# Operand waits and product order of the tensor engine in the split-precision matmuls of the expert activation and expert output stages

A Trainium2 kernel in raw Bass, reviewed for correctness before it was run.

## The reference

~~~python
import math
import jax, jax.numpy as jnp
from jax import lax
import numpy as np
D_MODEL = 1024
BATCH = 1
SEQ = 512
DEPTH = 1
DEC_BATCH = 8
DEC_SEQ = 4
PAST_LEN = 2048
PAGE_SIZE = 128
SSD_HEADS = 8
SSD_HEAD_DIM = 64
SSD_INNER = SSD_HEADS * SSD_HEAD_DIM
SSD_GROUPS = 2
SSD_STATE = 128
SSD_CONV = 4
SSD_CHUNK = 128
CONV_DIM = SSD_INNER + 2 * SSD_GROUPS * SSD_STATE
ATT_HEADS = 8
ATT_HEAD_DIM = 64
ATT_INNER = ATT_HEADS * ATT_HEAD_DIM
IDX_HEADS = 8
IDX_DIM = 64
TOPK_MAX = 256
Q_BLOCK = 128
N_BUCKETS = 32
MAX_DISTANCE = 128
MEM_TOKENS = 256
MEM_HEADS = 4
MEM_HEAD_DIM = 128
MEM_INNER = MEM_HEADS * MEM_HEAD_DIM
PEER_HEADS = 8
PEER_KEYS = 128
PEER_EXPERTS = PEER_KEYS * PEER_KEYS
PEER_HALF = 128
PEER_QDIM = 2 * PEER_HALF
PEER_TOPK = 16
PEER_BLOCK = 128
MIX_WIDTH = SSD_INNER + ATT_INNER
IN_SPLITS = (SSD_INNER, CONV_DIM, SSD_HEADS, ATT_INNER, ATT_INNER, ATT_INNER, IDX_HEADS * IDX_DIM, IDX_DIM, IDX_HEADS)
IN_COLS = sum(IN_SPLITS)
ALPHA = (2.0 * DEPTH) ** 0.25
BETA = (8.0 * DEPTH) ** -0.25
LN_EPS = 1e-5
kernel_name = "hymba_ssd_dsa_peer_decode_step"
def layer_norm(x, g, b):
    xf = x.astype(jnp.float32)
    mu = jnp.mean(xf, axis=-1, keepdims=True)
    var = jnp.mean(jnp.square(xf - mu), axis=-1, keepdims=True)
    return ((xf - mu) * lax.rsqrt(var + LN_EPS)).astype(x.dtype) * g + b
def gated_rmsnorm(y, z, w):
    h = (y * jax.nn.silu(z)).astype(jnp.float32)
    h = h * lax.rsqrt(jnp.mean(h * h, axis=-1, keepdims=True) + LN_EPS)
    return h.astype(y.dtype) * w
def project_in(x, w_in):
    b, L, _ = x.shape
    points = [int(p) for p in np.cumsum(IN_SPLITS)[:-1]]
    z, xbc, dt_raw, q, k, v, q_idx, k_idx, w_idx = jnp.split(x @ w_in, points, axis=-1)
    q = q.reshape(b, L, ATT_HEADS, ATT_HEAD_DIM)
    k = k.reshape(b, L, ATT_HEADS, ATT_HEAD_DIM)
    v = v.reshape(b, L, ATT_HEADS, ATT_HEAD_DIM)
    q_idx = q_idx.reshape(b, L, IDX_HEADS, IDX_DIM) * (IDX_DIM ** -0.5)
    w_idx = w_idx * (IDX_HEADS ** -0.5)
    return z, xbc, dt_raw, q, k, v, q_idx, k_idx, w_idx
def causal_conv(xbc, buf, w, bias):
    L = xbc.shape[1]
    full = jnp.concatenate([buf, xbc], axis=1)
    out = full[:, 0:L] * w[0]
    for tap in range(1, SSD_CONV):
        out = out + full[:, tap:tap + L] * w[tap]
    return jax.nn.silu(out + bias), full[:, -(SSD_CONV - 1):]
def ssd_scan(x, dt, A, B, C, h0, chunk):
    b, L, H, P = x.shape
    nc = L // chunk
    rep = H // SSD_GROUPS
    B = jnp.repeat(B, rep, axis=2)
    C = jnp.repeat(C, rep, axis=2)
    xd = x * dt[..., None]
    a = (dt * A).astype(jnp.float32)
    resh = lambda t: t.reshape((b, nc, chunk) + t.shape[2:])
    xd, a, B, C = resh(xd), resh(a), resh(B), resh(C)
    a_cum = jnp.cumsum(a, axis=2)
    seg = a_cum[:, :, :, None, :] - a_cum[:, :, None, :, :]
    causal = jnp.tril(jnp.ones((chunk, chunk), dtype=bool))[None, None, :, :, None]
    decay = jnp.exp(jnp.where(causal, seg, -jnp.inf)).astype(x.dtype)
    scores = jnp.einsum('bcihn,bcjhn->bcijh', C, B)
    y_diag = jnp.einsum('bcijh,bcjhp->bcihp', scores * decay, xd)
    decay_to_end = jnp.exp(a_cum[:, :, -1:, :] - a_cum).astype(x.dtype)
    chunk_states = jnp.einsum('bcjhn,bcjh,bcjhp->bchpn', B, decay_to_end, xd)
    chunk_decay = jnp.exp(a_cum[:, :, -1, :]).astype(x.dtype)
    def step(h, inp):
        s, d = inp
        return h * d[:, :, None, None] + s, h
    h_final, h_starts = lax.scan(step, h0, (jnp.moveaxis(chunk_states, 1, 0), jnp.moveaxis(chunk_decay, 1, 0)))
    h_starts = jnp.moveaxis(h_starts, 0, 1)
    y_off = jnp.einsum('bcihn,bchpn,bcih->bcihp', C, h_starts, jnp.exp(a_cum).astype(x.dtype))
    return (y_diag + y_off).reshape(b, L, H, P), h_final
def ssd_mixer(z, xbc, dt_raw, conv_buf, h0, chunk, conv_w, conv_b, dt_bias, a_log, d_skip, norm_w):
    xbc_c, new_buf = causal_conv(xbc, conv_buf, conv_w, conv_b)
    xs, Bm, Cm = jnp.split(xbc_c, [SSD_INNER, SSD_INNER + SSD_GROUPS * SSD_STATE], axis=-1)
    b, L, _ = xs.shape
    xs = xs.reshape(b, L, SSD_HEADS, SSD_HEAD_DIM)
    Bm = Bm.reshape(b, L, SSD_GROUPS, SSD_STATE)
    Cm = Cm.reshape(b, L, SSD_GROUPS, SSD_STATE)
    dt = jax.nn.softplus(dt_raw + dt_bias)
    A = -jnp.exp(a_log)
    y, h = ssd_scan(xs, dt, A, Bm, Cm, h0, chunk)
    y = y + xs * d_skip[:, None]
    return gated_rmsnorm(y.reshape(b, L, SSD_INNER), z, norm_w), h, new_buf
def rel_bucket(dist):
    n = jnp.maximum(dist, 0)
    max_exact = N_BUCKETS // 2
    nf = jnp.maximum(n, 1).astype(jnp.float32)
    large = max_exact + (jnp.log(nf / max_exact) / math.log(MAX_DISTANCE / max_exact) * (N_BUCKETS - max_exact)).astype(jnp.int32)
    large = jnp.minimum(large, N_BUCKETS - 1)
    return jnp.where(n < max_exact, n, large)
def indexer_scores(q_idx, w_idx, k_idx):
    s = jax.nn.relu(jnp.einsum('bthd,bsd->bths', q_idx, k_idx))
    return jnp.einsum('bths,bth->bts', s, w_idx).astype(jnp.float32)
def sparse_attend(q, k_sel, v_sel, valid, bias):
    logits = jnp.einsum('bthd,btkhd->bthk', q, k_sel).astype(jnp.float32) * (ATT_HEAD_DIM ** -0.5)
    logits = logits + jnp.moveaxis(bias, -1, 2).astype(jnp.float32)
    logits = jnp.where(valid[:, :, None, :], logits, -jnp.inf)
    p = jax.nn.softmax(logits, axis=-1).astype(v_sel.dtype)
    return jnp.einsum('bthk,btkhd->bthd', p, v_sel)
def dsa_prompt(q, k, v, q_idx, w_idx, k_idx, rel_bias):
    b, S = q.shape[:2]
    topk = min(TOPK_MAX, S // 4)
    key_pos = jnp.arange(S)
    bidx = jnp.arange(b)[:, None, None]
    def block(i):
        t0 = i * Q_BLOCK
        qb = lax.dynamic_slice_in_dim(q, t0, Q_BLOCK, axis=1)
        qib = lax.dynamic_slice_in_dim(q_idx, t0, Q_BLOCK, axis=1)
        wib = lax.dynamic_slice_in_dim(w_idx, t0, Q_BLOCK, axis=1)
        pos_q = t0 + jnp.arange(Q_BLOCK)
        sc = indexer_scores(qib, wib, k_idx)
        sc = jnp.where(key_pos[None, None, :] <= pos_q[None, :, None], sc, -jnp.inf)
        _, sel = lax.top_k(sc, topk)
        valid = sel <= pos_q[None, :, None]
        bias = rel_bias[rel_bucket(pos_q[None, :, None] - sel)]
        return sparse_attend(qb, k[bidx, sel], v[bidx, sel], valid, bias)
    out = lax.map(block, jnp.arange(S // Q_BLOCK))
    return jnp.moveaxis(out, 0, 1).reshape(b, S, ATT_INNER)
def dsa_sample(q, k_new, v_new, q_idx, w_idx, kidx_new, cache_k, cache_v, cache_kidx, page_table, rel_bias):
    b, T = q.shape[:2]
    past = page_table.shape[1] * PAGE_SIZE
    L = past + T
    topk = min(TOPK_MAX, L // 4)
    kidx_past = cache_kidx[page_table].reshape(b, past, IDX_DIM)
    kidx_all = jnp.concatenate([kidx_past, kidx_new], axis=1)
    pos_q = past + jnp.arange(T)
    key_pos = jnp.arange(L)
    sc = indexer_scores(q_idx, w_idx, kidx_all)
    sc = jnp.where(key_pos[None, None, :] <= pos_q[None, :, None], sc, -jnp.inf)
    _, sel = lax.top_k(sc, topk)
    valid = sel <= pos_q[None, :, None]
    bidx = jnp.arange(b)[:, None, None]
    in_past = (sel < past)[..., None, None]
    sp = jnp.minimum(sel, past - 1)
    phys = page_table[bidx, sp // PAGE_SIZE]
    off = sp % PAGE_SIZE
    sn = jnp.clip(sel - past, 0, T - 1)
    k_sel = jnp.where(in_past, cache_k[phys, off], k_new[bidx, sn])
    v_sel = jnp.where(in_past, cache_v[phys, off], v_new[bidx, sn])
    bias = rel_bias[rel_bucket(pos_q[None, :, None] - sel)]
    return sparse_attend(q, k_sel, v_sel, valid, bias).reshape(b, T, ATT_INNER)
def mem_kv(mem, w_ck, w_cv):
    b, M, _ = mem.shape
    return (mem @ w_ck).reshape(b, M, MEM_HEADS, MEM_HEAD_DIM), (mem @ w_cv).reshape(b, M, MEM_HEADS, MEM_HEAD_DIM)
def mem_attend(h, mk, mv, w_cq, w_co):
    b, L, _ = h.shape
    q = (h @ w_cq).reshape(b, L, MEM_HEADS, MEM_HEAD_DIM)
    logits = jnp.einsum('blhd,bmhd->bhlm', q, mk).astype(jnp.float32) * (MEM_HEAD_DIM ** -0.5)
    p = jax.nn.softmax(logits, axis=-1).astype(mv.dtype)
    o = jnp.einsum('bhlm,bmhd->blhd', p, mv).reshape(b, L, MEM_INNER)
    return o @ w_co
def peer(h, wq, subkeys, u, v):
    shp = h.shape
    xt = h.reshape(-1, D_MODEL)
    n = xt.shape[0]
    nb = -(-n // PEER_BLOCK)
    xt = jnp.pad(xt, ((0, nb * PEER_BLOCK - n), (0, 0))).reshape(nb, PEER_BLOCK, D_MODEL)
    def block(xb):
        q = (xb @ wq).reshape(PEER_BLOCK, PEER_HEADS, 2, PEER_HALF)
        s = jnp.einsum('thpd,hpkd->thpk', q, subkeys).astype(jnp.float32)
        s_top, i_top = lax.top_k(s, PEER_TOPK)
        cand = (s_top[:, :, 0, :, None] + s_top[:, :, 1, None, :]).reshape(PEER_BLOCK, PEER_HEADS, PEER_TOPK * PEER_TOPK)
        cand_idx = (i_top[:, :, 0, :, None] * PEER_KEYS + i_top[:, :, 1, None, :]).reshape(PEER_BLOCK, PEER_HEADS, PEER_TOPK * PEER_TOPK)
        g_s, g_i = lax.top_k(cand, PEER_TOPK)
        e = jnp.take_along_axis(cand_idx, g_i, axis=-1)
        g = jax.nn.softmax(g_s, axis=-1).astype(xb.dtype)
        act = jax.nn.gelu(jnp.einsum('thed,td->the', u[e], xb))
        return jnp.einsum('the,thed->td', g * act, v[e])
    out = lax.map(block, xt).reshape(-1, D_MODEL)[:n]
    return out.reshape(shp)
def finish_layer(x, mixed, mk, mv, w_out, ln1_g, ln1_b, w_cq, w_co, ln2_g, ln2_b, peer_wq, peer_subkeys, peer_u, peer_v, ln3_g, ln3_b):
    h = layer_norm(ALPHA * x + mixed @ w_out, ln1_g, ln1_b)
    h = layer_norm(ALPHA * h + mem_attend(h, mk, mv, w_cq, w_co), ln2_g, ln2_b)
    return layer_norm(ALPHA * h + peer(h, peer_wq, peer_subkeys, peer_u, peer_v), ln3_g, ln3_b)
def setup_inputs(seed: int = 0) -> dict:
    key = jax.random.key(seed)
    ks = jax.random.split(key, 40)
    f32 = jnp.float32
    nrm = lambda k, shape, s=1.0: s * jax.random.normal(k, shape, f32)
    n_pages = PAST_LEN // PAGE_SIZE
    n_used = DEC_BATCH * n_pages
    n_pool = (5 * n_used) // 4 + 1
    page_table = jax.random.permutation(ks[0], n_pool)[:n_used].reshape(DEC_BATCH, n_pages).astype(jnp.int32)
    dt0 = jnp.exp(jax.random.uniform(ks[1], (SSD_HEADS,), f32, math.log(1e-3), math.log(1e-1)))
    return {
        "x_prompt": nrm(ks[2], (BATCH, SEQ, D_MODEL)),
        "mem_prompt": nrm(ks[3], (BATCH, MEM_TOKENS, D_MODEL)),
        "x_sample": nrm(ks[4], (DEC_BATCH, DEC_SEQ, D_MODEL)),
        "cache_k": nrm(ks[5], (n_pool, PAGE_SIZE, ATT_HEADS, ATT_HEAD_DIM)),
        "cache_v": nrm(ks[6], (n_pool, PAGE_SIZE, ATT_HEADS, ATT_HEAD_DIM)),
        "cache_kidx": nrm(ks[7], (n_pool, PAGE_SIZE, IDX_DIM)),
        "cache_mem_k": nrm(ks[8], (DEC_BATCH, MEM_TOKENS, MEM_HEADS, MEM_HEAD_DIM)),
        "cache_mem_v": nrm(ks[9], (DEC_BATCH, MEM_TOKENS, MEM_HEADS, MEM_HEAD_DIM)),
        "state_ssm": nrm(ks[10], (DEC_BATCH, SSD_HEADS, SSD_HEAD_DIM, SSD_STATE), 0.1),
        "state_conv": nrm(ks[11], (DEC_BATCH, SSD_CONV - 1, CONV_DIM)),
        "page_table": page_table,
        "w_in": nrm(ks[12], (D_MODEL, IN_COLS), D_MODEL ** -0.5),
        "conv_w": nrm(ks[13], (SSD_CONV, CONV_DIM), SSD_CONV ** -0.5),
        "conv_b": nrm(ks[14], (CONV_DIM,), 0.01),
        "dt_bias": dt0 + jnp.log(-jnp.expm1(-dt0)),
        "a_log": jnp.log(jax.random.uniform(ks[15], (SSD_HEADS,), f32, 1.0, 16.0)),
        "d_skip": 1.0 + nrm(ks[16], (SSD_HEADS,), 0.01),
        "ssd_norm_w": 1.0 + nrm(ks[17], (SSD_INNER,), 0.01),
        "rel_bias": nrm(ks[18], (N_BUCKETS, ATT_HEADS), 0.5),
        "w_out": nrm(ks[19], (MIX_WIDTH, D_MODEL), BETA * MIX_WIDTH ** -0.5),
        "ln1_g": 1.0 + nrm(ks[20], (D_MODEL,), 0.01),
        "ln1_b": nrm(ks[21], (D_MODEL,), 0.01),
        "w_cq": nrm(ks[22], (D_MODEL, MEM_INNER), D_MODEL ** -0.5),
        "w_ck": nrm(ks[23], (D_MODEL, MEM_INNER), D_MODEL ** -0.5),
        "w_cv": nrm(ks[24], (D_MODEL, MEM_INNER), D_MODEL ** -0.5),
        "w_co": nrm(ks[25], (MEM_INNER, D_MODEL), BETA * MEM_INNER ** -0.5),
        "ln2_g": 1.0 + nrm(ks[26], (D_MODEL,), 0.01),
        "ln2_b": nrm(ks[27], (D_MODEL,), 0.01),
        "peer_wq": nrm(ks[28], (D_MODEL, PEER_HEADS * PEER_QDIM), D_MODEL ** -0.5),
        "peer_subkeys": nrm(ks[29], (PEER_HEADS, 2, PEER_KEYS, PEER_HALF), PEER_HALF ** -0.5),
        "peer_u": nrm(ks[30], (PEER_EXPERTS, D_MODEL), D_MODEL ** -0.5),
        "peer_v": nrm(ks[31], (PEER_EXPERTS, D_MODEL), BETA * PEER_HEADS ** -0.5),
        "ln3_g": 1.0 + nrm(ks[32], (D_MODEL,), 0.01),
        "ln3_b": nrm(ks[33], (D_MODEL,), 0.01),
    }
def reference(x_prompt, mem_prompt, x_sample, cache_k, cache_v, cache_kidx, cache_mem_k, cache_mem_v,
              state_ssm, state_conv, page_table, w_in, conv_w, conv_b, dt_bias, a_log, d_skip, ssd_norm_w,
              rel_bias, w_out, ln1_g, ln1_b, w_cq, w_ck, w_cv, w_co, ln2_g, ln2_b,
              peer_wq, peer_subkeys, peer_u, peer_v, ln3_g, ln3_b):
    b_p = x_prompt.shape[0]
    z, xbc, dt_raw, q, k_p, v_p, q_idx, kidx_p, w_idx = project_in(x_prompt, w_in)
    conv0 = jnp.zeros((b_p, SSD_CONV - 1, CONV_DIM), x_prompt.dtype)
    h0 = jnp.zeros((b_p, SSD_HEADS, SSD_HEAD_DIM, SSD_STATE), x_prompt.dtype)
    ssd_out, ssm_p, conv_p = ssd_mixer(z, xbc, dt_raw, conv0, h0, SSD_CHUNK, conv_w, conv_b, dt_bias, a_log, d_skip, ssd_norm_w)
    att_out = dsa_prompt(q, k_p, v_p, q_idx, w_idx, kidx_p, rel_bias)
    memk_p, memv_p = mem_kv(mem_prompt, w_ck, w_cv)
    y_prompt = finish_layer(x_prompt, jnp.concatenate([ssd_out, att_out], axis=-1), memk_p, memv_p,
                            w_out, ln1_g, ln1_b, w_cq, w_co, ln2_g, ln2_b, peer_wq, peer_subkeys, peer_u, peer_v, ln3_g, ln3_b)
    t_s = x_sample.shape[1]
    z, xbc, dt_raw, q, k_s, v_s, q_idx, kidx_s, w_idx = project_in(x_sample, w_in)
    ssd_out, ssm_s, conv_s = ssd_mixer(z, xbc, dt_raw, state_conv, state_ssm, t_s, conv_w, conv_b, dt_bias, a_log, d_skip, ssd_norm_w)
    att_out = dsa_sample(q, k_s, v_s, q_idx, w_idx, kidx_s, cache_k, cache_v, cache_kidx, page_table, rel_bias)
    y_sample = finish_layer(x_sample, jnp.concatenate([ssd_out, att_out], axis=-1), cache_mem_k, cache_mem_v,
                            w_out, ln1_g, ln1_b, w_cq, w_co, ln2_g, ln2_b, peer_wq, peer_subkeys, peer_u, peer_v, ln3_g, ln3_b)
    return (y_prompt, y_sample, k_p, v_p, kidx_p, memk_p, memv_p, ssm_p, conv_p, k_s, v_s, kidx_s, ssm_s, conv_s)
_drawn_inputs = setup_inputs
def setup_inputs(seed=0):
    import zlib
    import numpy as np
    out = dict(_drawn_inputs(seed))
    spreads = {}
    factors = {'conv_b': 3.202,
     'd_skip': 35.098,
     'ssd_norm_w': 151.983,
     'ln1_g': 62.067,
     'ln1_b': 59.095,
     'ln2_g': 49.932,
     'ln2_b': 58.642,
     'ln3_g': 164.717,
     'ln3_b': 170.594,
     'cache_k': 4.758,
     'cache_v': 3.798,
     'cache_kidx': 3.902,
     'rel_bias': 5.6}
    for name, (base, spread) in spreads.items():
        noise = np.random.default_rng([zlib.crc32(name.encode()), seed]).standard_normal(out[name].shape)
        drawn = base * np.exp(spread * noise) if base else spread * noise
        out[name] = __import__('jax').numpy.asarray(drawn.astype(out[name].dtype))
    for name, factor in factors.items():
        out[name] = (out[name] * factor).astype(out[name].dtype)
    return out
~~~

## The kernel before

This version passed the check below.

Parts that the change does not touch are left out, as marked.

~~~python
import itertools
from contextlib import ExitStack
import numpy as np
import concourse.bass as bass
from concourse import mybir
F32 = mybir.dt.float32
F32R = mybir.dt.float32r
I32 = mybir.dt.int32
U32 = mybir.dt.uint32
ALU = mybir.AluOpType
ACT = mybir.ActivationFunctionType
AX_X = mybir.AxisListType.X
P = 128
D = 1024
KD = D // P
SEQ, NB, TS = 512, 8, 4
NS = NB * TS
NT = SEQ + NS
HALF = NT // 2
NTILE = SEQ // P + 1
STILE = NTILE - 1
H, HD = 8, 64
CONV = 1024
NPAGE, PAGE = 16, 128
PAST = NPAGE * PAGE
NKEY = PAST + NS
NBUCKET = 32
KV_RING, KV_STEP = 12, 256
MH, MD, MEM = 4, 128, 256
PH, NKEYS, TOPK = 8, 128, 16
ALPHA = 2.0 ** 0.25
EPS = 1e-5
NOT_SELECTED = -1e30
NOT_CAUSAL = -2e38
PICKED = -3e38
OFF_Z, OFF_XBC, OFF_DT, OFF_Q, OFF_K, OFF_V, OFF_QI, OFF_KI, OFF_WI = (
    0, 512, 1536, 1544, 2056, 2568, 3080, 3592, 3656)
B_XBC, B_Q, B_K, B_QI, NBLK = 0, 8, 12, 16, 20
S_KI, S_DT, S_WI, NSMALL = 0, 64, 72, 80
ATT_CONST = (("w_mask", 2 * NS), ("low_new", NS), ("lowneg_new", NS), ("t_sel", TS), ("t_rows", TS),
             ("bucket_keys", 512 + NS), ("head_mask", 4 * H), ("expand_rows", 2 * P), ("out_mask", 512),
             ("t_sum", NB // 2 * TS), ("same_token", P), ("earlier_part", P))
SAME_AT = sum(n for _, n in ATT_CONST[:[n for n, _ in ATT_CONST].index("same_token")])
NSEL = 4 * NS + TS
PART = 512 + NS
VEC = {}
# ... lines 47 to 50 left out
NVEC = _at
CONSTS = 14
# ... lines 53 to 66 left out
class Ctx:
    def __init__(self, nc, A):
        self.nc, self.A = nc, A
        self.stack, self.sems = ExitStack(), []
        self.psum = self.stack.enter_context(nc.psum_tensor("psum", [P, 8, 512], F32))
# ... lines 72 to 74 left out
    def keep(self, stack, name, shape, side="left"):
        return stack.enter_context(self.nc.sbuf_tensor(name, shape, F32, side=side))
    def sem(self, name, software_dma=False):
        s = self.nc.alloc_semaphore(name)
# ... lines 79 to 81 left out
    def reset_semaphores(self):
# ... lines 83 to 93 left out
        for s in self.sems:
            self.nc.release_semaphore(s)
        self.sems = []
KIDX_SP = 4
SAMPLE_K = min(256, (PAST + TS) // 4)
ROUNDS_IN_FRONT = 13
# ... lines 100 to 110 left out
def sample_rounds(c, link, first, end):
    V = c.nc.vector
# ... lines 113 to 136 left out
def stage_front(c):
    nc, A, bank = c.nc, c.A, c.bank
    RING = 3
    NROWS = (NB + 1) * (TS + 3)
    with ExitStack() as es:
        def sb(name, shape, dt=F32):
            return es.enter_context(nc.sbuf_tensor(name, shape, dt))
# ... lines 144 to 183 left out
        NKC, HB, HT = PAST // 512, NB // 2, H * TS
# ... lines 185 to 232 left out
        with nc.Block() as block:
# ... lines 234 to 301 left out
            def _(pe):
# ... lines 303 to 345 left out
                def fold_rows(kind):
                    dst = take((kind + "sum",))
                    pe.wait_ge(f["emptied"], at[(kind, STILE)] + 1)
                    nc.tensor.matmul(dst[0:NS], c.fold[:], parts, start=True, stop=True).then_inc(f["filled"], 1)
                def bias_rows():
                    dst = take(("bias",))
# ... lines 352 to 743 left out
            def _(dve):
                V = nc.vector
# ... lines 746 to 980 left out
def stage_attention(c):
    nc, A, bank = c.nc, c.A, c.bank
    NTP = SEQ // P
    BW = 2 * P
    HT, HB = H * TS, NB // 2
    NKC = PAST // 512
    KS = KV_STEP
    NST = PAST // KS
    UP = KS // PAGE
    NP_NEW = NKC * 512
    stop_k = SAMPLE_K
    with ExitStack() as es:
        def sb(name, shape, dt=F32):
            return es.enter_context(nc.sbuf_tensor(name, shape, dt))
        T = sb("Tbias", [P, H, BW])
        L = sb("logits", [P, 2, SEQ])
        E = sb("probs", [P, 2, SEQ])
        PT = sb("probsT", [P, 2, NTP, P])
        mx, den, rden = sb("mx", [P, 2, H]), sb("den", [P, 2, H]), sb("rden", [P, H])
        o = sb("att", [P, 512])
        LS = sb("logitsS", [P, 2, NKEY])
# ... lines 1002 to 1014 left out
        RB = sb("RB", [TS * NBUCKET, HB, H, TS])
        Q = sb("Qblk", [P, 2, 4, HB, H, TS])
        PTS = sb("PTS", [P, NPAGE + 1, P])
# ... lines 1018 to 1041 left out
        NU = 4 * NST * HB
        with nc.Block() as block:
# ... lines 1044 to 1307 left out
            def _(dve):
                V = nc.vector
# ... lines 1310 to 1406 left out
                F = ROUNDS_IN_FRONT
# ... lines 1408 to 1424 left out
def layer_norm(c, link, r, mv, n, gb, out, pre, sqrt_done, count, done):
    V = c.nc.vector
# ... lines 1427 to 1434 left out
WQ_RING = 3
EARLY_Q = 2
def stage_mix_memory(c):
# ... lines 1438 to 1440 left out
    with ExitStack() as es:
        def sb(name, shape, dt=F32):
            return es.enter_context(nc.sbuf_tensor(name, shape, dt))
# ... lines 1444 to 1457 left out
        PT = sb("pT_mem", [P, MH, 2, P])
# ... lines 1459 to 1469 left out
        SCALE = MD ** -0.5
        def logit_bank(i, h):
            return bank[6 + h // 2][0:rows(i), (h % 2) * MEM:(h % 2 + 1) * MEM]
        with nc.Block() as block:
# ... lines 1474 to 1689 left out
            def _(act):
# ... lines 1691 to 1745 left out
                def row_parts(made, first, done):
                    act.wait_ge(made, 1)
                    for half in range(2):
                        ins = nc.scalar.activation(parts[:, half], bank[first + half][:], ACT.Copy)
                    ins.then_inc(done, 1)
                def weights_sample():
# ... lines 1752 to 1805 left out
            def _(dve):
                V = nc.vector
# ... lines 1808 to 1869 left out
NCAND = TOPK + (TOPK - 1) * 8
class Router:
# ... lines 1872 to 1880 left out
    def part(self, x, found, head, res, part):
# ... lines 1882 to 1884 left out
        if part == 0:
            self.top16(b.v16[:, 0], i16[:, i, 0], x[:, 0:NKEYS])
        elif part == 1:
            self.top16(b.v16[:, 1], i16[:, i, 1], x[:, NKEYS:2 * NKEYS])
            link(V.tensor_scalar(b.cand[:, 0:TOPK], b.v16[:, 1], b.v16[:, 0, 0:1], None, ALU.add))
            link(V.tensor_tensor(b.cand[:, TOPK:NCAND].rearrange("p (a b) -> p a b", a=TOPK - 1),
# ... lines 1891 to 1915 left out
    def rows_of(self, res, first, n, out):
        V, link, b, s = self.V, self.link, self.c.route, slice(first, first + n)
        link(V.scalar_tensor_tensor(b.idf[:, 0:n], res[:, 1, s], float(NKEYS), res[:, 0, s], ALU.mult, ALU.add))
        src = b.idf[:, 0:n]
        link(V.tensor_copy(out, src.rearrange("p (g s) -> p g s", s=GS) if n == 64 else src), self.c.ids_ready)
class RouteBuffers:
    def __init__(self, c, stack):
        def sb(name, shape, dt=F32):
            return stack.enter_context(c.nc.sbuf_tensor(name, shape, dt))
# ... lines 1925 to 1928 left out
        self.i16f, self.eq = sb("i16f", [P, BATCH, 2, TOPK]), sb("eq", [P, 2, TOPK, TOPK])
        self.res = c.vecs[:, 0:3 * PH * TOPK].rearrange("p (q n) -> p q n", q=3)
        self.idf = c.vecs[:, 3 * PH * TOPK:3 * PH * TOPK + 64]
        self.SS = sb("S_sample", [P, 2, 2 * NKEYS])
BATCH = 4
ROUTED = 7
GS = 4
NG = NKEYS // GS
GR = GS + 1
def score_programs(c, room):
    nc, A, bank = c.nc, c.A, c.bank
    NJ = 2 * PH
    RING = WQ_RING
    S, hH, hL = c.S, c.hH, c.hL
    sizes = (RING * KD * P, NJ * NKEYS, 2 * NT, 2 * ROUTED * NKEYS)
    ends = list(itertools.accumulate(sizes))
    part = [room[:, end - n:end] for n, end in zip(sizes, ends)]
    wq = c.wq
    sk = part[1].rearrange("p (j n) -> p j n", j=NJ)
    qp = part[2].rearrange("p (i n) -> p i n", i=2)
    S0 = part[3]
    SS = c.route.SS
    sk_in, q_mm, q_ev = c.sem("sk_in"), c.sem("rq_mm"), c.sem("rq_ev")
    wq_in = c.wq_in
    s_mm, s_ev = c.sem("rs_mm"), c.sem("rs_ev")
    c.s_ev = s_ev
    h_split, d_own = c.sem("h_split"), c.sem("score_dve")
    u, uH, uL = c.u, c.uH, c.uL
    def pool_scores(pool):
        for k in range(2):
            gather_u(c, pool, k)
    def sp_scores(sp):
        for j in range(NJ):
            if j >= RING:
                sp.wait_ge(q_mm, j - RING + 1)
                sp.dma_start(wq[:, j % RING], A["wq_blk"][j]).then_inc(wq_in[j % RING], 16)
            if j == 1:
                sp.dma_start(sk[:], A["subkeysT"]).then_inc(sk_in, 16)
        for q in range(1, 4):
            sp.dma_start(c.h[q * NS:(q + 1) * NS, STILE], c.h[0:NS, STILE]).then_inc(c.h_rep, 16)
        for n in range(RAW):
            sp.dma_start(u[:, n], A["uT"][n]).then_inc(c.u_in[n], 16)
    def pe_scores(pe):
        def scores(j):
            pe.wait_ge(q_ev, j + 1)
            if j == 0:
                pe.wait_ge(sk_in, 16)
            if j >= 2:
                pe.wait_ge(s_ev, 2 * (j - 1))
            quarter = slice(j // 2 % 4 * NS, (j // 2 % 4 + 1) * NS)
            for t in range(NTILE):
                dst = bank[4 + j % 2][:, t * P:(t + 1) * P] if t < STILE else bank[6 + j % 2][quarter, 0:P]
                ins = nc.tensor.matmul(dst, qp[:, j % 2, cols(t)], sk[:, j], start=True, stop=True)
            ins.then_inc(s_mm, 1)
        for j in range(NJ):
# ... lines 1984 to 1995 left out
    def act_scores(act):
        def scores(j):
            act.wait_ge(s_mm, j + 1)
            if j == 2 * ROUTED:
                act.wait_ge(h_split, 2 * KD)
            quarter = slice(j // 2 % 4 * NS, (j // 2 % 4 + 1) * NS)
            dst, i = (S0, j) if j < 2 * ROUTED else (c.S0_last, j - 2 * ROUTED)
            nc.scalar.activation(dst[:, i * NKEYS:(i + 1) * NKEYS], bank[4 + j % 2][:, 0:P], ACT.Copy)
            nc.scalar.activation(SS[quarter, j // 8, (j % 2) * NKEYS:(j % 2 + 1) * NKEYS],
                                 bank[6 + j % 2][quarter, 0:P], ACT.Copy).then_inc(s_ev, 1)
            nc.scalar.activation(S[:, :, j * NKEYS:(j + 1) * NKEYS],
                                 bank[4 + j % 2][:, P:STILE * P].rearrange("p (t n) -> p t n", t=STILE - 1),
                                 ACT.Copy).then_inc(s_ev, 1)
        for j in range(NJ):
# ... lines 2010 to 2016 left out
            for n in (0,) if j == NJ - 2 else range(1, AHEAD) if j == NJ - 1 else ():
                act.wait_ge(c.u_in[n], 16)
                nc.scalar.activation(uH[:, n], u[:, n], ACT.Copy).then_inc(c.u_hi, 1)
        scores(NJ - 1)
    def dve_scores(dve):
        V = nc.vector
        for k in range(KD):
            V.tensor_copy(hH[:, k], c.hT[:, k, P:SEQ]).then_inc(h_split, 1)
            dve.wait_ge(h_split, 2 * k + 1)
            V.tensor_tensor(hL[:, k], c.hT[:, k, P:SEQ], hH[:, k].bitcast(F32), ALU.subtract).then_inc(h_split, 1)
        dve.wait_ge(h_split, 2 * KD)
        b = c.route
        router = Router(c, dve, Link(dve, d_own))
        for h in range(ROUTED):
            dve.wait_ge(s_ev, 4 * (h + 1))
            keys = slice(h * 2 * NKEYS, (h + 1) * 2 * NKEYS)
            for i in range(3):
                router.part(S0[:, keys], b.first, h, c.res0, i)
# ... lines 2035 to 2054 left out
TB = 32
NTB = (SEQ - P) // TB
ND = SEQ - P
GCOL = GS * ND
UNIT = 4
U_STEP = 4
TSTEP = P // (UNIT * U_STEP)
LEAD = 4
STEP_COLS = ((2,) * 7 + (1,), (9, 4, 4, 4, 4, 3, 4, 3), (9, 5, 4, 4, 5, 4, 4, 5), (9, 3, 3, 2, 3, 3, 2, 3))
STEP_DOTS = ((0, 0, 1, 1, 1, 2, 2, 2), (13, 4, 3, 3, 3, 3, 4, 3), (8,) + (5,) * 7, (7, 6, 7, 8, 7, 7, 8, 8))
TAIL_DOTS = (3, 3, 3, 2, 2, 1)
RAW = 3
RU = 4
AHEAD = 3
RH = 4
RB = 3
RG = 5
PUNIT = P // UNIT
GATE_LEAD = 2
RA = 3
BY_DVE = UNIT // 2
STORES = 4
ACTS_BEHIND = 5
GATES_BEHIND = 7
NDOT = NG * GR
def at(r, step, base):
    return base if r is None else r * step + base
def dot_at(k):
    return (k // GS, k % GS) if k < NG * GS else (k - NG * GS, GS)
# ... lines 2084 to 2091 left out
def low_u(c, dve, n):
    dve.wait_ge(c.u_hi, n + 1)
    if n >= RU:
        dve.wait_ge(c.u_mm, n - RU + 1)
    c.nc.vector.tensor_tensor(c.uL[:, n % RU], c.u[:, n % RAW], c.uH[:, n % RU].bitcast(F32),
                              ALU.subtract).then_inc(c.u_split, 1)
def stage_activate(c):
    nc, A, bank = c.nc, c.A, c.bank
    S, hH, hL = c.S, c.hH, c.hL
    with ExitStack() as es:
        def sb(name, shape, dt=F32):
            return es.enter_context(nc.sbuf_tensor(name, shape, dt))
        u, uH, uL = c.u, c.uH, c.uL
        u_in, u_hi, u_split = c.u_in, c.u_hi, c.u_split
        a = c.acts
        slot_ij = c.bcol[:].rearrange("p b n -> p (b n)").rearrange("p (u q t) -> p u q t", u=PUNIT, q=2)
# ... lines 2108 to 2111 left out
        G = c.G[:].rearrange("p (a j t) -> p a j t", a=2, t=TB)
# ... lines 2113 to 2118 left out
        BUNIT = TB // UNIT
        NUNIT = ND // UNIT
# ... lines 2121 to 2125 left out
        def steps(columns, dot, tile_pre, gates_out, late_picks, tile_gates, slots_in, hots, unit, route, flush):
# ... lines 2127 to 2167 left out
            tile_pre(STILE)
            for i, more in enumerate(TAIL_DOTS):
                columns(n)
                n += 1
# ... lines 2172 to 2184 left out
        with nc.Block() as block:
            @block.sync
            def _(sp):
                sp_scores(sp)
                def columns(n):
                    if n >= RAW:
                        sp.wait_ge(u_split, n - RAW + 1)
                        sp.dma_start(u[:, n % RAW], A["uT"][n]).then_inc(u_in[n % RAW], 16)
                    if n >= ACTS_BEHIND:
# ... lines 2194 to 2215 left out
                for i in range(STORES):
                    store_gates(NTB - 1, i)
                for n in range(NKEYS - ACTS_BEHIND, NKEYS):
                    store_acts(n)
                for i in range(2):
# ... lines 2221 to 2231 left out
            def _(act):
                act_scores(act)
                def high_u(n):
                    act.wait_ge(u_in[n % RAW], 16 * (n // RAW) + 16)
                    if n >= RU:
                        act.wait_ge(u_mm, n - RU + 1)
                    nc.scalar.activation(uH[:, n % RU], u[:, n % RAW], ACT.Copy).then_inc(u_hi, 1)
                def columns(n):
                    if n + AHEAD < NKEYS:
                        high_u(n + AHEAD)
                    act.wait_ge(u_mm, n + 1)
# ... lines 2243 to 2294 left out
            def _(dve):
                dve_scores(dve)
                V = nc.vector
# ... lines 2298 to 2337 left out
                def scores_of(t, h):
                    return c.S0_last if t == 0 else S[:, t - 1, h * 2 * NKEYS:(h + 1) * 2 * NKEYS]
                def rest_of_first(i):
                    if i < 3:
                        router.part(scores_of(0, ROUTED), b.first, ROUTED, c.res0, i)
                    elif i == 3:
                        router.convert(b.first, BATCH)
                    elif i < 8:
                        router.pick(i, c.res0)
                    else:
                        router.rows_of(c.res0, 64, 64, c.ids[:, NG // 2:NG, 0:GS])
                def rest_of_second(i):
                    if i < 3:
                        router.part(scores_of(1, ROUTED), b.second, ROUTED, b.res, i)
                    elif i == 3:
                        router.convert(b.second, BATCH)
                    else:
                        router.pick(i, b.res)
                def rest_of_sample(i):
                    if i < 3:
                        router.part(b.SS[:, 1], b.sample, 1, c.resS, i)
                    elif i == 3:
                        router.convert(b.sample, 2)
                    elif i < 6:
                        router.pick(i - 4, c.resS)
                    elif i == 6:
                        router.rows_of(c.resS, 0, 2 * TOPK, c.ids[:, :, GS])
                def route(p, st, i):
                    if p == 0:
                        slot = st * U_STEP + i
                        for k in range(slot * 17 // 32, (slot + 1) * 17 // 32):
                            rest_of_first(k) if k < 9 else rest_of_second(k - 9)
                    elif p == STILE - 1:
                        rest_of_sample(st * U_STEP + i)
                    else:
                        if st == 0 and i == 2:
                            dve.wait_ge(res_mm, p)
                        if i < 3:
                            router.part(scores_of(p + 1, st), b.first, st, b.res, i)
                        elif st % BATCH == BATCH - 1:
                            router.convert(b.first, BATCH)
                        elif st >= BATCH:
                            router.pick(st - BATCH, b.res)
                        if st == PH - 1 and i == 2:
                            router.pick(BATCH - 1, b.res)
                def columns(n):
                    if n >= AHEAD + 3:
                        low_u(c, dve, n)
                steps(columns, dot, tile_pre, nothing, late_picks, tile_gates, nothing, hots, nothing, route, nothing)
                dve.wait_ge(c.dot_done, NDOT)
                dve.wait_ge(res_ready, STILE + 1)
            @block.tensor
            def _(pe):
                pe_scores(pe)
                def columns(n):
                    if n == 2:
                        pe.wait_ge(c.s_ev, 4 * PH)
                    pe.wait_ge(u_split, n + 1)
                    if n >= 4:
                        pe.wait_ge(u_act, n - 3)
                    parts = [(w, x, d) for d in range(KD) for w, x in ((uH, hH), (uH, hL), (uL, hH))]
                    for m, (w, x, d) in enumerate(parts):
                        ins = nc.tensor.matmul(column[n % 4][:, 0:ND], w[:, n % RU, d], x[:, d], start=m == 0,
                                               stop=m == len(parts) - 1)
                    ins.then_inc(u_mm, 1)
                def slots_in(p):
                    pe.wait_ge(res_ready, p + 1)
                    for q in range(3):
                        ins = nc.tensor.transpose(bank[5][:, q * P:(q + 1) * P], b.res[:, q], c.ident[:])
                    ins.then_inc(res_mm, 1)
                def unit(p, st, i):
                    n = unit_of(p, st, i)
                    pe.wait_ge(gated, n + 1)
                    if n >= RB:
                        pe.wait_ge(g_ev, n - RB + 1)
                    for q in range(UNIT):
                        ins = nc.tensor.matmul(bank[2 + n % RB].rearrange("p (j t) -> p t j", t=UNIT)[:, q],
                                               hot[:, n % RH, q], hot[:, n % RH, UNIT + q], start=True, stop=True)
                    ins.then_inc(g_mm, 1)
                steps(columns, nothing, nothing, nothing, nothing, nothing, slots_in, nothing, unit, nothing, nothing)
FINAL = (0, 1, STILE, 2, 3)
SHARED = 2
def stage_experts(c):
    nc, A, bank = c.nc, c.A, c.bank
    with ExitStack() as es:
        def sb(name, shape, dt=F32):
            return es.enter_context(nc.sbuf_tensor(name, shape, dt))
        vH, vL = sb("vH", [P, GS, D], F32R), sb("vL", [P, GS, D], F32R)
        v_rest, G_rest, a_rest = sb("v_rest", [P, GS - 2, D]), sb("G_rest", [P, GCOL]), sb("a_rest", [P, GS, ND])
        v = c.v_raw + [v_rest[:, j] for j in range(GS - 2)]
        G, a = [c.G_group[0], G_rest[:]], [c.a_group[0], a_rest[:]]
        wf = sb("wf", [P, 2, ND])
        wH, wL = sb("wH", [P, GS, ND], F32R), sb("wL", [P, GS, ND], F32R)
        vg = sb("v_gather", [P, GR, D])
        idx = sb("idx_now", [P, 2, GR], U32)
# ... lines 2433 to 2441 left out
        vg_in = [c.sem(f"vg_in{s}", True) for s in range(GR)]
        w_done, v_split, w_full, w_hi = c.sem("w_done"), c.sem("v_split"), c.sem("w_full"), c.sem("w_hi")
        v_hi, v_mm = c.sem("v_hi"), c.sem("v_mm")
        idx_now, idx_seen = c.sem("idx_now"), c.sem("idx_seen")
        gelu_done, acc0, accS, w_taken = c.sem("gelu_done"), c.sem("acc_first"), c.sem("acc_sample"), c.sem("w_taken")
# ... lines 2447 to 2455 left out
        with nc.Block() as block:
            @block.sync
            def _(sp):
                for j in range(2, GS):
                    sp.dma_start(v[j], A["v_rows"][j]).then_inc(v_in[j], 16)
                for i in range(RA):
                    sp.wait_ge(c.a_stored[i], 16 * len(range(i, NKEYS, RA)))
                def body(r, b):
                    if r is None and b == 0:
                        return
                    g, p = at(r, 2, b), b % 2
                    sp.wait_ge(w_done, g * GS + GS)
                    sp.dma_start(G[p], A["gates"][g] if r is None else
                                 A["gates"][bass.ds(g, 1)].rearrange("a p n -> p (a n)")).then_inc(G_in[p], 16)
                    src = A["acts"][g * GS:(g + 1) * GS] if r is None else A["acts"][bass.ds(g * GS, GS)]
                    sp.dma_start(a[p], src.rearrange("j p t -> p j t")).then_inc(G_in[p], 16)
                    for j in range(GS):
                        n = g * GS + j
                        sp.wait_ge(v_split, n + 1)
                        src = A["v_rows"][n:n + 1] if r is None else A["v_rows"][bass.ds(n, 1)]
                        sp.dma_start(v[j], src.rearrange("a p n -> p (a n)")).then_inc(v_in[j], 16)
                    if r is None and b == 1:
                        sp.dma_start(gb[:], A["ln3"].to_broadcast([P, 2, D])).then_inc(fin["gb"], 16)
                        sp.dma_start(same[:], A["att_const"][:, SAME_AT:SAME_AT + NS]).then_inc(fin["same"], 16)
                loop(sp, body)
                for i, t in enumerate(FINAL):
                    if i < SHARED:
                        sp.wait_ge(fin["out_shared"], i + 1)
# ... lines 2484 to 2489 left out
            def _(pool):
# ... lines 2491 to 2499 left out
                def body(r, b):
                    g, p = at(r, 2, b), b % 2
                    more = r is not None or b < NG - 1
                    if more:
                        src = ids[:, (g + 1) * GR:(g + 2) * GR] if r is None else ids[:, bass.ds(g * GR + GR, GR)]
                        nc.gpsimd.tensor_copy(idx[:, 1 - p], src).then_inc(idx_now, 1)
                    if more:
# ... lines 2507 to 2518 left out
                pool.wait_ge(fin["gb"], 16)
                for i, t in enumerate(FINAL[:SHARED]):
                    pool.wait_ge(fin["normed"], i + 1)
                    nc.gpsimd.tensor_tensor(out[:, t], out[:, t], gb[:, 0], ALU.mult).then_inc(fin["gain"], 1)
# ... lines 2523 to 2525 left out
            def _(act):
                def body(r, b):
                    g = at(r, 2, b)
                    for j in range(GS):
                        n = g * GS + j
                        act.wait_ge(v_in[j], g * 16 + 16)
                        act.wait_ge(v_mm, n + 1)
                        nc.scalar.activation(vH[:, j], v[j], ACT.Copy).then_inc(v_hi, 1)
                        if r is None and (b, j) == (0, 0):
                            nc.scalar.activation(gact[:], c.dot[:], ACT.Gelu_apprx_tanh).then_inc(gelu_done, 1)
                        act.wait_ge(w_full, n + 1)
                        nc.scalar.activation(wH[:, j], wf[:, j % 2], ACT.Copy).then_inc(w_hi, 1)
                loop(act, body)
                for i, t in enumerate(FINAL):
                    n, m = rows(t), st[:, min(i, SHARED)]
                    act.wait_ge(fin["pre"], i + 1)
# ... lines 2542 to 2547 left out
            def _(dve):
                V = nc.vector
                for sem, n in ((v_split, GS), (w_done, 2 * GS)):
                    dve.sem_inc(sem, n)
                def gather_weights():
# ... lines 2553 to 2560 left out
                def product(r, b, j):
                    g, p = at(r, 2, b), b % 2
                    if j == 0:
                        dve.wait_ge(G_in[p], at(r, 1, b // 2) * 32 + 32)
                    dve.wait_ge(w_done, g * GS + (j + 2 * GS - 1))
                    V.tensor_tensor(wf[:, j % 2].rearrange("p (b t) -> p b t", b=NTB),
                                    a[p][:, j].rearrange("p (b t) -> p b t", b=NTB),
                                    G[p].rearrange("p (b j t) -> p b j t", b=NTB, j=GS)[:, :, j],
                                    ALU.mult).then_inc(w_full, 1)
                def split(r, b, j):
                    n = at(r, 2, b) * GS + j
                    dve.wait_ge(v_hi, n + 1)
                    V.tensor_tensor(vL[:, j], v[j], vH[:, j].bitcast(F32), ALU.subtract).then_inc(v_split, 1)
                    dve.wait_ge(w_hi, n + 1)
                    V.tensor_tensor(wL[:, j], wf[:, j % 2], wH[:, j].bitcast(F32), ALU.subtract).then_inc(w_done, 1)
                def add(r, b, s):
                    g, p = at(r, 2, b), b % 2
# ... lines 2578 to 2582 left out
                def body(r, b):
                    g, p = at(r, 2, b), b % 2
                    first = r is None and b == 0
                    for j in range(GS):
                        product(r, b, j)
                        if j:
                            split(r, b, j - 1)
                        elif not first:
                            split(r, b - 1, GS - 1)
                        if first and j == GS - 1:
                            gather_weights()
                        if j == (GS - 1 if first else 0):
                            V.tensor_copy(wnow[:, p], gws[:, g * GR:(g + 1) * GR] if r is None else
                                          gws[:, bass.ds(g * GR, GR)]).then_inc(w_taken, 1)
                            dve.wait_ge(w_taken, g + 1)
# ... lines 2598 to 2605 left out
                def norm_shared(i, src):
# ... lines 2607 to 2609 left out
                    link(V.bn_aggr(m[:, 12:14], m[:, 0:12]))
                    link(V.tensor_scalar(m[:, 14:15], m[:, 13:14], EPS, None, ALU.add), fin["pre"])
                    dve.wait_ge(fin["sqrt"], i + 1)
                    link(V.reciprocal(m[:, 15:16], m[:, 14:15]))
                    link(V.tensor_scalar(m[:, 13:14], m[:, 12:13], m[:, 15:16], -1.0, ALU.mult, ALU.mult), fin["shift"])
                for i, t in enumerate(FINAL):
                    n = rows(t)
                    if i >= SHARED and t < STILE:
                        dve.wait_ge(fin["normed"], SHARED)
                    if t == 0:
                        dve.wait_ge(acc0, NG * GS + 1)
                    elif t < STILE:
                        dve.wait_ge(fin["tile"], t)
                    else:
                        dve.wait_ge(fin["sample"], 1)
                    for q in range(2 if 0 < t < STILE else 0):
                        cs = slice(q * 512, (q + 1) * 512)
                        link(V.scalar_tensor_tensor(resid[0:n, cs], c.h[0:n, t, cs], ALPHA, bank[2 * (t - 1) + q][0:n, :],
                                                    ALU.mult, ALU.add))
                    src = y0 if t == 0 else resid if t < STILE else c.psum[:, 6:8, :].rearrange("p q n -> p (q n)")
                    if i < SHARED:
                        norm_shared(i, src)
                    else:
                        layer_norm(c, link, src, st[:, SHARED], n, gb, out[:, t], fin["pre"], fin["sqrt"], i + 1, fin["out"])
            @block.tensor
            def _(pe):
                pe.sem_inc(v_mm, GS)
                def products(n, j, t):
                    for q in range(2):
                        for m, (w, x) in enumerate(((wH, vH), (wL, vH), (wH, vL))):
                            ins = nc.tensor.matmul(
                                bank[2 * t + q], w[:, j, t * P:(t + 1) * P], x[:, j, q * 512:(q + 1) * 512],
                                start=n == 0 and m == 0, stop=n == NKEYS - 1 and m == 2)
                    return ins
                def body(r, b):
                    g = at(r, 2, b)
                    if r is None and g == NG - 1:
                        for t in range(STILE - 1):
                            for j in range(GS):
                                if t == 0:
                                    pe.wait_ge(w_done, g * GS + j + 1 + 2 * GS)
                                    pe.wait_ge(v_split, g * GS + j + 1 + GS)
                                ins = products(g * GS + j, j, t)
                            ins.then_inc(fin["tile"], 1)
                            if t == 0:
                                pe.wait_ge(accS, NG + 1)
                                pe.wait_ge(fin["same"], 16)
                                for q in range(2):
                                    ins = nc.tensor.matmul(bank[6 + q][0:NS, :], same[:],
                                                           yS[:, q * 512:(q + 1) * 512], start=True, stop=True)
                                ins.then_inc(fin["sample"], 1)
                        return
                    for j in range(GS):
                        n = g * GS + j
                        pe.wait_ge(w_done, n + 1 + 2 * GS)
                        pe.wait_ge(v_split, n + 1 + GS)
                        for t in range(STILE - 1):
                            ins = products(n if r is None else -1, j, t)
                        ins.then_inc(v_mm, 1)
                loop(pe, body)
def build(nc, A, upto=99, dump=None):
    c = Ctx(nc, A)
    with c.stack, ExitStack() as right:
        c.ident = c.keep(c.stack, "ident", [P, P])
        c.iota = c.keep(c.stack, "iota", [P, P])
        c.tri = c.keep(c.stack, "tri", [P, P])
        c.low = c.keep(c.stack, "low", [P, P])
        c.lowneg = c.keep(c.stack, "lowneg", [P, P])
        c.ones = c.keep(c.stack, "ones", [P, P])
        c.triS = c.keep(c.stack, "triS", [NS, NS])
        c.lowS = c.keep(c.stack, "lowS", [NS, NS])
        c.lowSneg = c.keep(c.stack, "lowSneg", [NS, NS])
        c.onesS = c.keep(c.stack, "onesS", [NS, NS])
        c.bsel = c.keep(c.stack, "bsel", [NS, NB])
        c.bcol = c.keep(c.stack, "bcol", [P, NB, NS])
        c.vecs = c.keep(c.stack, "vecs", [P, NVEC])
        c.fold = c.keep(c.stack, "fold", [P, NS])
        c.const = {"ident": c.ident, "iota": c.iota, "tri": c.tri, "low": c.low, "lowneg": c.lowneg, "ones": c.ones, "triS": c.triS, "lowS": c.lowS, "lowSneg": c.lowSneg, "onesS": c.onesS, "bsel": c.bsel, "bcol": c.bcol}
        memory = ExitStack()
        c.stack.enter_context(memory)
        c.mkT, c.mv = c.keep(memory, "mkT", [P, MH, MEM]), c.keep(memory, "mv_rows", [P, 2, 512])
        with ExitStack() as mid:
            c.mixedT = c.keep(mid, "mixedT", [P, KD, NT])
            with ExitStack() as att:
                c.qT = c.keep(att, "qT", [P, 4, NT])
# ... lines 2695 to 2703 left out
                c.bias_rows = nc.dram_tensor("bias_rows", [P, H * 3 * P], F32, kind="Internal").ap()
                c.ptab = att.enter_context(nc.sbuf_tensor("ptab", [1, NB * NPAGE], I32))
# ... lines 2706 to 2729 left out
        c.ids, c.dot = c.stack.enter_context(nc.sbuf_tensor("gather_ids", [P, NG, GR], U32)), c.keep(c.stack, "dots", [P, NG, GR])
        c.ids_ready, c.dot_done, c.h_rep = c.sem("ids_ready"), c.sem("dot_done"), c.sem("h_rep")
        if dump and upto <= 6:
            return dump(c)
        c.S = c.keep(c.stack, "S", [P, STILE - 1, 2 * PH * NKEYS])
        c.acts = c.keep(c.stack, "acts", [P, RA, ND])
        c.G_group, c.a_group = [c.S[:, 0, 0:GCOL]], [c.S[:, 1, 0:GCOL].rearrange("p (j t) -> p j t", j=GS)]
        c.v_raw = [c.S[:, 2, j * D:(j + 1) * D] for j in range(2)]
        c.v_in, c.G_in = [c.sem(f"v_in{i}") for i in range(GS)], [c.sem(f"G_in{i}") for i in range(2)]
        c.u_in, c.a_stored = [c.sem(f"u_in{i}") for i in range(RAW)], [c.sem(f"a_stored{i}") for i in range(RA)]
        c.u_hi, c.u_split = c.sem("u_hi"), c.sem("u_split")
        with ExitStack() as routed:
            c.route = RouteBuffers(c, routed)
            c.hH = routed.enter_context(nc.sbuf_tensor("hH", [P, KD, ND], F32R))
            c.hL = routed.enter_context(nc.sbuf_tensor("hL", [P, KD, ND], F32R))
            c.S0_last = c.hT[:].rearrange("p k n -> p (k n)")[:, KD * NT - 2 * NKEYS:KD * NT]
            c.ug = c.keep(routed, "u_gather", [P, RG, D])
            c.ug_in = [c.sem(f"ug_in{i}", True) for i in range(RG)]
            c.u = c.keep(routed, "u_raw", [P, RAW, KD, P])
            c.uH, c.uL = (routed.enter_context(nc.sbuf_tensor(n, [P, RU, KD, P], F32R)) for n in ("uH", "uL"))
# ... lines 2750 to 2752 left out
def shape_constants():
# ... lines 2754 to 2786 left out
    k["expand_rows"] = np.tile(np.stack([(np.arange(NS)[:, None] == ((g * half + b4) * TS + t)[None, :])
                                         for g in range(2)], 1).astype(f), (4, 1, 1))
    k["low_new"] = np.tile(k["k_lowS"], (4, 1))
    k["lowneg_new"] = np.tile(k["k_lowSneg"], (4, 1))
# ... lines 2791 to 2796 left out
    k["out_mask"] = np.tile((hh[:, None] == (np.arange(512) // HD)[None, :]).astype(f), (half, 1))
    k["t_sum"] = ((b4 * TS + t)[:, None] == np.arange(half * TS)[None, :]).astype(f)
    k["t_sel"] = (np.arange(P)[:, None] % TS == np.arange(TS)[None, :]).astype(f)
    k["w_mask"] = ((np.arange(2)[None, :, None] * half + b4[:, None, None]) * TS + t[:, None, None]
                   == np.arange(NS)[None, None, :]).astype(f)
# ... lines 2802 to 2806 left out
def layouts(x):
# ... lines 2808 to 2816 left out
    out = {
# ... lines 2818 to 2830 left out
        "rel_bias_rows": np.tile(x["rel_bias"], (TS, 1)),
# ... lines 2832 to 2843 left out
        "wq_blk": chunks(x["peer_wq"]).reshape(P, KD, 2 * PH, P).transpose(2, 0, 1, 3),
        "subkeysT": x["peer_subkeys"].reshape(2 * PH, NKEYS, P).transpose(2, 0, 1),
        "uT": x["peer_u"].reshape(NKEYS, NKEYS, KD, P).transpose(1, 3, 2, 0),
        "u_rows": x["peer_u"].reshape(NKEYS, NKEYS, D).transpose(1, 0, 2),
        "v_rows": x["peer_v"].reshape(NKEYS, NKEYS, D).transpose(1, 0, 2),
    }
    out.update(shape_constants())
    return {n: c(a) for n, a in out.items()}
OUTPUTS = {
# ... lines 2853 to 2856 left out
SHAPES = {
# ... lines 2858 to 2862 left out
def kernel(**inputs):
# ... lines 2864 to 2867 left out
    for name, a in layouts({k: np.asarray(v) for k, v in inputs.items()}).items():
        arrays[f"in_{name}"] = a
        A[name] = nc.dram_tensor(f"in_{name}", a.shape, mybir.dt.from_np(a.dtype), kind="ExternalInput").ap()
    for name, shape in OUTPUTS.items():
        A[name] = nc.dram_tensor(f"out_{name}", shape, F32, kind="ExternalOutput").ap()
    A["gates"] = nc.dram_tensor("gate_table", [NG, P, GCOL], F32, kind="Internal").ap()
    A["acts"] = nc.dram_tensor("activation_table", [NKEYS, P, ND], F32, kind="Internal").ap()
# ... lines 2875 to 2878 left out
~~~

## The change

Both expert stages form a near-fp32 product from three F32R products: high by high, high by low, and low by high. The tensor engine used to wait for both halves of its operands before starting any of the three. In the activation stage the new order issues the products that read `uH` first and delays the wait for `uL` until the first matmul that reads it; in the expert stage, the last group apart, it issues the product of the two high halves first and delays the wait for each low half until the first matmul that reads it. The rounding on ScalarE and the subtraction on VectorE can then overlap with matmul work.

~~~diff
--- before.py
+++ after.py
@@ -1952,8 +1952,9 @@
     wq_in = c.wq_in
     s_mm, s_ev = c.sem("rs_mm"), c.sem("rs_ev")
     c.s_ev = s_ev
     h_split, d_own = c.sem("h_split"), c.sem("score_dve")
+    c.h_split = h_split
     u, uH, uL = c.u, c.uH, c.uL
     def pool_scores(pool):
         for k in range(2):
             gather_u(c, pool, k)
@@ -2391,13 +2392,17 @@
                 pe_scores(pe)
                 def columns(n):
                     if n == 2:
                         pe.wait_ge(c.s_ev, 4 * PH)
-                    pe.wait_ge(u_split, n + 1)
+                    pe.wait_ge(u_hi, n + 1)
+                    if n == 0:
+                        pe.wait_ge(c.h_split, 2 * KD)
                     if n >= 4:
                         pe.wait_ge(u_act, n - 3)
-                    parts = [(w, x, d) for d in range(KD) for w, x in ((uH, hH), (uH, hL), (uL, hH))]
+                    parts = [(uH, x, d) for d in range(KD) for x in (hH, hL)] + [(uL, hH, d) for d in range(KD)]
                     for m, (w, x, d) in enumerate(parts):
+                        if m == 2 * KD:
+                            pe.wait_ge(u_split, n + 1)
                         ins = nc.tensor.matmul(column[n % 4][:, 0:ND], w[:, n % RU, d], x[:, d], start=m == 0,
                                                stop=m == len(parts) - 1)
                     ins.then_inc(u_mm, 1)
                 def slots_in(p):
@@ -2633,14 +2638,14 @@
                         layer_norm(c, link, src, st[:, SHARED], n, gb, out[:, t], fin["pre"], fin["sqrt"], i + 1, fin["out"])
             @block.tensor
             def _(pe):
                 pe.sem_inc(v_mm, GS)
-                def products(n, j, t):
+                def products(n, j, t, m):
+                    w, x = ((wH, vH), (wH, vL), (wL, vH))[m]
                     for q in range(2):
-                        for m, (w, x) in enumerate(((wH, vH), (wL, vH), (wH, vL))):
-                            ins = nc.tensor.matmul(
-                                bank[2 * t + q], w[:, j, t * P:(t + 1) * P], x[:, j, q * 512:(q + 1) * 512],
-                                start=n == 0 and m == 0, stop=n == NKEYS - 1 and m == 2)
+                        ins = nc.tensor.matmul(
+                            bank[2 * t + q], w[:, j, t * P:(t + 1) * P], x[:, j, q * 512:(q + 1) * 512],
+                            start=n == 0 and m == 0, stop=n == NKEYS - 1 and m == 2)
                     return ins
                 def body(r, b):
                     g = at(r, 2, b)
                     if r is None and g == NG - 1:
@@ -2648,9 +2653,10 @@
                             for j in range(GS):
                                 if t == 0:
                                     pe.wait_ge(w_done, g * GS + j + 1 + 2 * GS)
                                     pe.wait_ge(v_split, g * GS + j + 1 + GS)
-                                ins = products(g * GS + j, j, t)
+                                for m in range(3):
+                                    ins = products(g * GS + j, j, t, m)
                             ins.then_inc(fin["tile"], 1)
                             if t == 0:
                                 pe.wait_ge(accS, NG + 1)
                                 pe.wait_ge(fin["same"], 16)
@@ -2660,12 +2666,18 @@
                                 ins.then_inc(fin["sample"], 1)
                         return
                     for j in range(GS):
                         n = g * GS + j
-                        pe.wait_ge(w_done, n + 1 + 2 * GS)
-                        pe.wait_ge(v_split, n + 1 + GS)
-                        for t in range(STILE - 1):
-                            ins = products(n if r is None else -1, j, t)
+                        for m in range(3):
+                            if m == 0:
+                                pe.wait_ge(v_hi, n + 1)
+                                pe.wait_ge(w_hi, n + 1)
+                            elif m == 1:
+                                pe.wait_ge(v_split, n + 1 + GS)
+                            else:
+                                pe.wait_ge(w_done, n + 1 + 2 * GS)
+                            for t in range(STILE - 1):
+                                ins = products(n if r is None else -1, j, t, m)
                         ins.then_inc(v_mm, 1)
                 loop(pe, body)
 def build(nc, A, upto=99, dump=None):
     c = Ctx(nc, A)
~~~

## The check

The check is the build for the chip, then a run in the instruction-level simulator with its race detector on. The run must end, and the outputs must be finite and agree with the reference within bounds. The ways it can end:

A. it passes
B. a data race: two accesses to the same memory (SBUF, PSUM or DRAM) that nothing orders, a PSUM bank conflict among them
C. a semaphore race: a wait that different increments can meet, or an increment or clear that is not ordered with a wait and can change what the wait sees
D. deadlock or hang: instructions wait on each other for ever, whether the build finds the cycle, the simulator stops, or the run times out
E. NaN or inf turns up in an output or on the way
F. wrong values: finite, but they differ from the reference by more than the check allows
G. a read of memory that was never written or still holds another tile's data, or an access out of bounds
H. the build refuses the kernel: no space, an operand or instruction that the hardware rules do not allow, or a check of the builder such as low-precision accumulation
I. the chip stops the program with an error

## The review, before the run

**Activation columns: operands.** `uH` is written only by ScalarE, in `act_scores` for n = 0, 1, 2 and in `high_u(n + AHEAD)` afterwards. It is written once per n, in order, with one increment of `u_hi` each time. `pe.wait_ge(u_hi, n + 1)` therefore means that slot `n % RU` holds column n. VectorE already uses the same count in `low_u`.

`hH` and `hL` come from VectorE, and the old `u_split` wait covered them only through VectorE's program order. The first 16 matmuls no longer have that cover, so this is the place where the reordering could have lost an ordering. The new `pe.wait_ge(c.h_split, 2 * KD)` at n = 0 restores it. Each k gives two increments, so 8 × 2 = 16, which is the final value and includes every write of `hL`. `c.h_split` is set in `score_programs` beside `c.s_ev`, which the same function already reads.

**Low half.** `parts` has 16 `uH` entries followed by 8 `uL` entries. `m == 2 * KD` is entry 16, the first to read `uL`, so the `u_split` wait sits exactly there. `start` is on entry 0 and `stop` on entry 23. All 24 distinct triples are present.

**Ring reuse.** `u_mm` is still incremented on the last matmul, which follows the `u_split` wait. When `high_u` or `low_u` sees `u_mm >= n - RU + 1`, both the matmul reads and VectorE's read of the old `uH` are finished. The refill of raw `u` depends on `u_split`, which is unchanged.

**PSUM at the first columns.** Columns can now start earlier. `scores(15)` already makes the tensor engine wait for `q_ev >= 16`, so the projection banks are evacuated before column 0. Columns 2 and 3 keep the `s_ev >= 4 * PH` wait, which is 32 = 2 × 16 increments. From n = 4 the `u_act` wait is unchanged. The definition of `column` is not shown; its safety for n = 0 and 1 rests on those banks not being score banks. The placement of the n = 2 wait supports that.

**Expert output: counts.** `v_hi` and `w_hi` have no initial increment and rise once per n, so `n + 1` is right. `v_split` starts at GS and `w_done` at 2·GS, matching `n + 1 + GS` and `n + 1 + 2 * GS`. Pass 0 reads `wH` and `vH`, pass 1 reads `wH` and `vL`, and pass 2 reads `wL` and `vH`. Each wait precedes its first reader. The tuple order was changed to agree with the wait order.

**Expert reuse.** ScalarE overwrites `vH[j]` and then `wH[j]` for n + 4 after `v_mm >= n + 5`. With the initial 4, that means product n is complete. The increment is on the final t, q of m = 2, after all four waits, so VectorE's split of n is complete as well. VectorE's next `vL` and `wL` writes follow `v_hi` and `w_hi` of n + 4, which inherit that order.

**Accumulation flags.** The loop is now m, t, q. Each of banks 0–5 gets `start` only at n = 0, m = 0, its first matmul. Interleaved groups are in separate banks, so the bank-wide clear described in the Trainium skill's "PSUM — Partial Sum Buffer" harms no neighbour. Runtime trips pass −1 and set neither flag. The last group keeps its old strong waits, which imply the high halves, and runs all three passes per j. `stop` lands on n = 127, m = 2.

**Deadlock.** Every new wait was already implied by an old wait at the same trip. `u_split` follows `u_hi`, the `h_split` increments precede every `low_u`, `v_split` follows `v_hi`, and `w_done` follows `w_hi`. No cycle is added.

**Semaphore races.** The newly waited semaphores each have a single incrementing engine, in program order.

**Build and numerics.** The shapes, dtypes and 512-column limit are unchanged. Extra waits with runtime values in the loop add a little register work on the tensor engine. Only the summation order differs.

Least trust: the first columns, where the high-half matmuls now run without VectorE's ordering. `h_split`, `q_ev` and `s_ev` close it.

A 91%, B 4%, C 1%, D 1%, E 0.5%, F 1%, G 0.5%, H 1%, I 0%.

Forecast: A.

## The result

The version passed the check. It also gave the right result on a Trainium2 chip.

## Which parts matter

Each of these was run through the same check:

- the change without its part at lines 2395 to 2400 (from `pe.wait_ge(u_split, n + 1)`) of the kernel before: passed the check

## Why

The change replaces strong waits (one in the activation stage, two in the expert stage) with several weaker or later ones, so each matmul must still be ordered after the writes it reads.

**`hH` and `hL` at column 0.** VectorE writes both, and the old `u_split` wait covered them because `dve_scores` makes VectorE wait for `h_split` = 16 before it goes on to later work. The first 16 matmuls of a column now wait on `u_hi`, which ScalarE raises. The line `pe.wait_ge(c.h_split, 2 * KD)` at n = 0 restores the order. Each of the 8 chunks gives two increments, so 16 is the final count. No other wait shown on the tensor engine before column 0 plainly implies it. ScalarE's own `h_split` wait comes at score 14, and the lines that place it against the first `u_hi` increment are left out. Without this line the `hL` reads could have raced; that was not run.

**`uL`.** `parts` has 16 entries that use `uH`, then 8 that use `uL`. The `u_split` wait at `m == 2 * KD` precedes entry 16, the first reader. One entry later, the first `uL` read would have been unordered (not run).

**Ring reuse.** `u_mm` is raised by the last matmul, which follows both waits. `u_mm >= n - RU + 1` therefore still covers every read of the old slot, VectorE's read of `uH` included.

**Early PSUM writes.** Columns 0 and 1 may start earlier. In this stage the units use `bank[2 + n % RB]` with RB = 3, and the slots use `bank[5]`. That leaves banks 0, 1, 6 and 7 for four column banks, if none is shared. Banks 6 and 7 hold sample scores, and the n = 2 wait for `s_ev` = 32 fits columns 2 and 3 landing there. `column` itself is not shown.

**Expert passes.** Pass 0 reads `wH` and `vH` after `v_hi` and `w_hi` reach n + 1. Pass 1 reads `vL` after `v_split` reaches n + 5, with 4 preset. Pass 2 reads `wL` after `w_done` reaches n + 9, with 8 preset. The tuple order changed together with the waits. With the old tuple order, pass 1 would have read `wL` after only the `v_split` wait, while `split` writes `wL` after that increment: a race (not run). Omitting the preset from a threshold would have let that wait pass on an increment four or eight products too early (not run).

**Expert reuse.** Up to the last group, which does not raise it, `v_mm` is raised once per n, on the last matmul of pass 2. ScalarE's wait `act.wait_ge(v_mm, n + 1)`, with 4 preset, still means that product n − 4 is complete. Raising it after an earlier pass would have let `vH` be overwritten while pass 2 reads it (not run).

**Accumulation.** Six banks accumulate in interleaved order, now pass by pass, but each has one group. `start` fires only at n = 0, m = 0, the first matmul in each bank, and `stop` only at n = 127, m = 2.

**No new cycle.** VectorE makes `split` wait on `v_hi` and `w_hi` before raising `v_split` and `w_done`. The tensor engine therefore already depended on both high halves.

**What the runs settle.** The full change passed with the race detector on. It also passed without the activation rewrite, so the expert rewrite holds on its own. No run has the activation rewrite alone, and none removes a single new wait, so necessity rests on the code. No timing is shown.

## On a chip

The version also gave the right result on a Trainium2 chip, so the pass carried over in the run reported. The Trainium skill's "PSUM — Partial Sum Buffer" says that the chip raises no error when one accumulation group clears another's bits, so on a chip a slip there would show only as wrong numbers. How often the chip was run, and whether the overlap saves time, is not shown.

## The review in hindsight

The forecast was right. The deciding step was to treat each narrowed wait as the loss of everything the old wait implied, and to find `hH` and `hL` among those: "The first 16 matmuls no longer have that cover". It then matched `2 * KD` to 16 increments. It also checked that entry 16 is the first `uL` reader and that "Each wait precedes its first reader" in the expert passes, with the presets counted.

One place was closed more weakly than the code allows. For columns 0 and 1 it leaned on "The placement of the n = 2 wait supports that". The shown lines `bank[2 + n % RB]` with `RB = 3` and `bank[5]` leave banks 0, 1, 6 and 7 for the four columns if none is shared, and with the n = 2 wait this points to banks 0 and 1 for columns 0 and 1. That is a firmer argument, though `column` is still not shown. The step from `q_ev >= 16` to "the projection banks are evacuated" is also an inference: `q_ev` is shown guarding the reads of `qp`, but its increments and the projection banks are in lines left out.

## What to carry to other kernels

When a wait is replaced by a weaker one, list every buffer the old wait covered, including those covered only through the producer's earlier work, and find a wait that still orders each. When a product is split into passes, match the order of passes to the order of waits, and check each threshold against the preset increments. Keep the increment that frees the operands on the last matmul of the last pass, and, where a PSUM bank holds a single accumulation group as here, check that `start` is on that group's first matmul in the new order and on no other.
